# A change to a kernel

A Trainium2 kernel in Tile. Each change is traced through the code before it is run; then its result is given, and at the end why.

## The inputs

From the reference program:

~~~python
D_MODEL = 2048
BATCH = 1
SEQ = 256
DEPTH = 1
CTX_LEN = 256
GRID_W = 64
MIX = D_MODEL
N_GROUPS = 4
GROUP = MIX // N_GROUPS
CHUNK = 64
EPS = 1e-6
GLA_HEADS = 4
GLA_DV = GROUP // GLA_HEADS
GLA_DK = GLA_DV // 2
GLA_LR = 16
GLA_TAU = 16.0
GDN_HEADS = 4
GDN_DK = GROUP // GDN_HEADS
GDN_DV = GDN_DK
CONV_W = 3
RW_HEAD = 64
RW_HEADS = GROUP // RW_HEAD
RW_DECAY_LR = 32
RW_A_LR = 32
RW_GATE_LR = 96
RW_DECAY_SCALE = math.exp(-0.5)
RW_GN_EPS = 64e-5
FFN = -(-(8 * D_MODEL) // (3 * 256)) * 256
PROJ_WIDTHS = (
    GLA_HEADS * GLA_DK, GLA_HEADS * GLA_DK, GROUP, GROUP, GLA_LR,
    3 * GROUP, GROUP, 2 * GDN_HEADS, 2 * GDN_HEADS,
    GROUP, GROUP, GROUP,
    3 * GROUP, RW_DECAY_LR + RW_A_LR, RW_GATE_LR,
)
PROJ = sum(PROJ_WIDTHS)
kernel_name = 'hybrid_parallel_groups_flow_block'
_first_inputs = setup_inputs
_narrow_inputs = setup_inputs
~~~

The reference program's inputs, by name, type and shape:

~~~text
x: float32 [1, 256, 2048]
c: float32 [1, 2048]
ctx: float32 [1, 256, 2048]
c_ctx: float32 [2048]
ada_w: float32 [1, 2048, 12288]
ada_b: float32 [1, 12288]
norm1_g: float32 [1, 2048]
norm2_g: float32 [1, 2048]
w_in: float32 [1, 2048, 6848]
w_out: float32 [1, 2048, 2048]
gla_a_up: float32 [1, 2, 16, 256]
gla_a_b: float32 [1, 2, 256]
gla_norm_g: float32 [1, 128]
gdn_conv: float32 [1, 3, 1536]
gdn_a_log: float32 [1, 2, 4]
gdn_dt_bias: float32 [1, 2, 4]
gdn_norm_g: float32 [1, 128]
sc_conv: float32 [1, 3, 512]
rw_mu_rkv: float32 [1, 2, 1536]
rw_mu_wa: float32 [1, 2, 64]
rw_w0: float32 [1, 2, 512]
rw_w2: float32 [1, 2, 32, 512]
rw_a0: float32 [1, 2, 512]
rw_a2: float32 [1, 2, 32, 512]
rw_g2: float32 [1, 96, 512]
rw_kk: float32 [1, 512]
rw_ka: float32 [1, 512]
rw_rk: float32 [1, 8, 64]
rw_gn_w: float32 [1, 512]
rw_gn_b: float32 [1, 512]
ffn_w_gu: float32 [1, 2048, 11264]
ffn_w_down: float32 [1, 5632, 2048]
final_g: float32 [2048]
~~~

## The kernel

This version passes the check below. Parts that the changes do not touch are left out, as marked.

~~~python
import math
from contextlib import ExitStack
import numpy as np
import concourse.bass as bass
import concourse.tile as tile
from concourse import mybir
from concourse._compat import with_exitstack
F32 = mybir.dt.float32
F32R = mybir.dt.float32r
AF = mybir.ActivationFunctionType
ALU = mybir.AluOpType
PSUM = bass.MemoryType.PSUM
DRAM = bass.MemoryType.DRAM
P = 128
D = 2048
KT = D // P
T = 256
# ... lines 18 to 122 left out
    first = a[:, :, 0:2].transpose(3, 1, 0, 2, 4).reshape(KT * P, KT * 2 * P)
# ... lines 124 to 133 left out
def block_kernel(ctx: ExitStack, tc: tile.TileContext, x, cx, ada_first, ada_later, ada_b, w_in, w_early, w_out,
                 w_gu, w_down, final_g, consts, params, small, out):
    nc = tc.nc
    V, A, G, TE = nc.vector, nc.scalar, nc.gpsimd, nc.tensor
# ... lines 138 to 142 left out
    def mk(pool, shape, tag, bufs=None, dt=F32):
        pool = sub.get(tag[:3], pool) if pool is sub.get("mx") else pool
        return pool.tile(list(shape), dt, tag=tag, name=nm(tag), bufs=bufs)
    def act(o, i, f, scale=1.0, bias=0.0):
        return A.activation(o, i, f, bias=bias, scale=scale)
    def acopy(o, i, scale=None):
        if scale is None:
            A.activation(o, i, AF.Copy)
        else:
            A.activation(o, i, AF.Copy, scale=scale)
    def tt(o, a, b, op, e=None):
        (e or V).tensor_tensor(out=o, in0=a, in1=b, op=op)
    def ts(o, a, s1, op0, s2=None, op1=None, e=None):
        if s2 is None:
            (e or V).tensor_scalar(out=o, in0=a, scalar1=s1, scalar2=None, op0=op0)
        else:
            (e or V).tensor_scalar(out=o, in0=a, scalar1=s1, scalar2=s2, op0=op0, op1=op1)
    def stt(o, a, s, b, op0, op1, e=None):
        (e or V).scalar_tensor_tensor(out=o, in0=a, scalar=s, in1=b, op0=op0, op1=op1)
    def mm(o, l, r, start=True, stop=True):
        return TE.matmul(o, l, r, start=start, stop=stop)
    def bcast(ap, axis, n):
        a = ap.unsqueeze(axis)
        shp = list(a.shape)
        shp[axis] = n
        return a.to_broadcast(shp)
    MUL, ADD, SUB, MIN, MAX = ALU.mult, ALU.add, ALU.subtract, ALU.min, ALU.max
    keep = ctx.enter_context(tc.tile_pool(name="keep", bufs=1))
# ... lines 171 to 173 left out
    ident = mk(keep, [P, P], "ident")
    ones = mk(keep, [P, P], "ones")
# ... lines 176 to 183 left out
    def pc(name, i=0, n=1, lo=0, hi=P):
        return par[lo:hi, POFF[name] + i:POFF[name] + i + n]
# ... lines 186 to 191 left out
    def split(raw, who, pool=None):
# ... lines 193 to 202 left out
    def logsig(o, zin, tmp, lo=0, hi=P, bias=0.0, badd=None):
        act(tmp, zin, AF.Abs, bias=bias)
        act(tmp, tmp, AF.Exp, scale=-1.0)
# ... lines 206 to 211 left out
    def rsqrt(o, i, scale, eps):
        act(o, i, AF.Ln, scale=scale, bias=cst[eps])
        act(o, o, AF.Exp, scale=-0.5)
    gate_dram = mk(dram, [1, D], "gated")
    def ada_pieces(ci, bank_of, tmp):
# ... lines 217 to 228 left out
        def finish():
            ps = st["ps"]
            row = wraw()
            if ci == 2:
                G.memset(row, 0.0)
                for g in range(4):
                    nc.sync.dma_start(row[32 * g:32 * g + 1, :], ada_b[0:1, ci * D + g * 512: ci * D + (g + 1) * 512])
                tt(row, ps, row, ADD)
                for g in range(4):
                    nc.sync.dma_start(gate_dram[0:1, g * 512:(g + 1) * 512], row[32 * g:32 * g + 1, :])
                return
            acopy(row, ps)
            pt = bank_of([P, 4, 4, 32])
            for b in range(4):
                TE.transpose(pt[:, b].rearrange("p a c -> p (a c)"), row[:, b * P:(b + 1) * P], ident)
            t = modB if ci == 3 else modA
            tt(t[:, 2, :].rearrange("p (g b) -> p g b", b=4), pt[:, :, :, 0].rearrange("p b g -> p g b"),
               pc("adab", ci * 16, 16).rearrange("p (g b) -> p g b", b=4), ADD)
            if ci == 4:
                stt(t[:, 2, :], t[:, 2, :], 1.0, pc("n2g", 0, 16), ADD, MUL)
# ... lines 249 to 252 left out
        A.activation(junk, src, AF.Square, accum_out=ss)
# ... lines 254 to 263 left out
    kp = mix.enter_context(tc.tile_pool(name="kp", bufs=1, reuse_waits="tile"))
    C = mk(kp, [P, NCONST - P], "consts")
    sw = mk(kp, [P, 3072], "sw")
# ... lines 267 to 269 left out
    onesbd, istack = cc("onesbd"), cc("istack", 64)
    strict = [cc("strict0", 64), cc("strict1", 64)]
    caus = [cc("caus0"), cc("caus1")]
    dlm = [cc("dl0"), cc("dl1")]
# ... lines 274 to 278 left out
    class Ring:
# ... lines 280 to 286 left out
        def next(self):
            self.i += 1
            return self.t[self.i % len(self.t)]
    bd = [Ring(kp, f"bd{i}_", [P, 4, 2, 64], 1) for i in range(4)]
# ... lines 291 to 299 left out
    with ExitStack() as st:
        s0 = st.enter_context(tc.tile_pool(name="s0", bufs=1))
        ps0 = st.enter_context(tc.tile_pool(name="ps0", bufs=1, space=PSUM))
# ... lines 303 to 322 left out
        def turn(xs, k2):
            pt = mk(ps0, [P, 2, T], "pt", 1)
# ... lines 325 to 329 left out
        with tc.tile_pool(name="s1", bufs=1, reuse_waits="tile") as s1:
# ... lines 331 to 333 left out
        s2 = st.enter_context(tc.tile_pool(name="s2", bufs=1, reuse_waits="tile"))
        acc = [mk(ps0, [P, 2, T], f"acc{i}") for i in range((NE + 1) // 2)]
        done = [open_bank(t.rearrange("p a b -> p (a b)")) for t in acc]
        def first_vectors(kt):
# ... lines 338 to 349 left out
            pm = mk(ps0, [P, 2, 2], "pt", 1)
# ... lines 351 to 369 left out
        for kt in range(KT):
# ... lines 371 to 411 left out
    with mix:
# ... lines 413 to 428 left out
        def put_state(key, t):
            SD[key] = mk(dram, [P, P], "sd_" + "_".join(map(str, key)))
            A.dma_start(SD[key], t)
        def get_state(key, tag):
            t = mk(mx, [P, P], tag, 2)
            nc.sync.dma_start(t, SD[key])
            return t
        pb = mix.enter_context(tc.tile_pool(name="pb", bufs=1, space=PSUM))
        mx = mix.enter_context(tc.tile_pool(name="mx", bufs=1, reuse_waits="tile"))
        sub["mx"] = mx
        cur = ["b"]
        def PB(shape, tag="e"):
            tag = tag if tag == "big" else tag + cur[0]
            return mk(pb, shape, tag, 2 if tag in ("big", "ea") else 1)
# ... lines 443 to 452 left out
        def load_nT():
# ... lines 454 to 463 left out
            for kt in range(KT):
# ... lines 465 to 469 left out
                pt = PB([P, T], "big")
# ... lines 471 to 501 left out
        def t1(tag, bufs=1):
            return mk(mx, [P, T], tag, bufs)
# ... lines 504 to 509 left out
        def fetch(name, i, tag, bufs=1, s=1):
            t = t1(tag, bufs)
            if (s, name, i) in XR:
                nc.sync.dma_start(t, XR[s, name, i])
            else:
                G.tensor_copy(t, HAND[name])
            return t
        def sigmoid(o):
            act(o, o, AF.Exp, scale=-1.0)
            act(o, o, AF.Ln, bias=cst["one"])
            act(o, o, AF.Exp, scale=-1.0)
        def silu_to(o, z, tag):
            tmp = t1(tag, 1)
# ... lines 523 to 534 stand in the diff
                acopy(dq[sl], nL[sl, :, sl])
            dg = mk(mx, [P, 4, 16], iv + "D", 1)
            ts(dg, dq[:, :, 0:16], even, MUL)
            stt(dg, dq[:, :, 16:32], odd, dg, MUL, ADD)
            dx = mk(mx, [P, 4, 15], iv + "d", 1)
            for low, us in groups.items():
                us_ = slice(us[0], us[-1] + 1)
                a, b = (dg[:, us_, 0:15], dg[:, us_, 14::-1]) if low else (dg[:, us_, 1:16], dg[:, us_, 15:0:-1])
                ts(dx[:, us_], b, lo8, MUL)
                stt(dx[:, us_], a, hi8, dx[:, us_], MUL, ADD)
            sel = mk(mx, [P, 4, 8, 15], iv + "R", 1)
            tt(sel, bcast(dx, 2, 8), row8.unsqueeze(1).unsqueeze(3).to_broadcast([P, 4, 8, 15]), MUL)
            pr = PB([P, 480])
# ... lines 548 to 554 stand in the diff
            for st in range(15):
                n = i = 15 - st
# ... lines 557 to 564 stand in the diff
                   blk16.unsqueeze(1).unsqueeze(3).to_broadcast([P, len(us), 8, 16]), MUL)
            nxt = iv + "XT", 1 if len(levels) == 2 and rhs is not None else 2
            XT = mk(mx, [P, 4, P], *nxt)
            pt = PB([P, 4, P], "l")
            for c in range(4):
                TE.transpose(pt[:, c], X[:, c], ident)
            acopy(XT, pt)
            for b in levels:
                last = b == levels[-1]
                Lo = mk(mx, [P, 4, P], iv + "L", 1)
                tt(Lo, nL, bcast(lev[b], 1, 4), MUL)
                if last and rhs is not None:
                    pa = PB([P, 4, w], "l")
                    for c in range(4):
                        mm(pa[:, c], X[:, c], rhs[:, c])
                    a = mk(mx, [P, 4, P], iv + "W", 1)
# ... lines 581 to 587 left out
                    for c in range(4):
                        mm(pa[:, c], X[:, c], g[:, c, :w])
                    acopy(out, pa)
                    return
                pv = PB([P, 4, P], "l")
                for c in range(4):
                    mm(pv[:, c], Lo[:, c], XT[:, c])
                W = mk(mx, [P, 4, P], iv + "W", 1)
                tt(W, pv, idb, ADD)
                px = PB([P, 4, P], "l")
                for c in range(4):
# ... lines 599 to 605 stand in the diff
                    acopy(XTn, pxt)
                    XT = XTn
                acopy(Xn, px)
                X = Xn
            return X
        def smalls(sm):
            cur[0] = "b"
            smd = []
            for d in range(2):
                t = mk(mx, [P, T], f"smd{d}", 2)
                G.memset(t, 0.0)
                smd.append(t)
            V.tensor_copy(smd[0][0:16], sm[0:16])
            for d in range(2):
                t = smd[d]
                ts(t[64:128], sm[64:128], om_mus[64:128, d:d + 1], MUL)
# ... lines 622 to 648 left out
            for c in range(2):
                pt = PB([P, 3, P])
# ... lines 651 to 653 left out
            cum = mk(mx, [P, 2, 4, 2], "gcum", 2)
            beta = mk(mx, [P, 2, 4, 2], "gbeta", 2)
# ... lines 656 to 670 left out
            kes = mk(mx, [P, 2, 4, 2], "gkes", 2)
            tt(kes, end, cum, SUB)
            act(kes, kes, AF.Exp)
            dec = mk(mx, [P, 2, 4, 2], "gdec", 2)
            act(dec, end, AF.Exp)
            nbe = mk(mx, [P, 2, 4, 2], "gnbe", 2)
            act(nbe, cum, AF.Exp)
            nb = mk(mx, [P, 2, 4, 2], "gnb", 2)
# ... lines 679 to 692 left out
        def shift(o, src, col_i, d):
            acopy(o, src, scale=om_mu[:, col_i:col_i + 1])
            mu = pc("mu", col_i)
            if d == 0:
                stt(o[:, 1:], src[:, :T - 1], mu, o[:, 1:], MUL, ADD)
            else:
                stt(o[:, :T - 1], src[:, 1:], mu, o[:, :T - 1], MUL, ADD)
        def c64(ap):
            return ap.rearrange("p (c t) -> p c t", t=64)
        def halves(dst, src, eng):
            for hh in range(2):
                sl = slice(64 * hh, 64 * hh + 64)
                if eng is A:
                    acopy(dst[sl, :, hh, :], src[sl])
                elif eng is G:
# ... lines 708 to 713 stand in the diff
                A.dma_start(Y[i], y)
                return
# ... lines 716 to 732 stand in the diff
                mm(pn, onesbd, sq)
                ri = sq
                rsqrt(ri, pn, 1.0, "eps")
                kk = t1("rw_kk")
# ... lines 737 to 785 stand in the diff
                plv = pl.rearrange("p c (q j) -> p (c q) j", q=2)
                for hh in range(2):
# ... lines 788 to 818 stand in the diff
                for hh in range(2):
                    sl = slice(64 * hh, 64 * hh + 64)
                    tt(KH[sl, :, hh, :], pka[sl, :, 0:64], ka[sl, :, 0:64], ADD)
                if s == 1:
                    Ah = mk(mx, [P, 4, 64], "rw_Ah", 1)
                    tt(Ah, pka[:, :, 64:P], ka[:, :, 64:P], ADD)
                pe = PB([P, 4, w], "l")
                for c in range(4):
                    mm(pe[:, c], kt_[:, c], F[:, c, :w])
                for hh in range(2):
                    sl = slice(64 * hh, 64 * hh + 64)
# ... lines 830 to 839 stand in the diff
                    if n < 3 or s == 0:
                        mm(pS, f2(KH[:, c]), vt[:, c], True, S is None)
                        if S is not None:
                            mm(pS, f2(EB[:, c]), S, False, True)
                    if s == 1:
                        mm(po, vt[:, c], Ah[:, c], True, False)
# ... lines 846 to 876 stand in the diff
                stt(o[:, 1:], z[:, :T - 1], taps[0], o[:, 1:], MUL, ADD)
                stt(o[:, :T - 1], z[:, 1:], taps[2], o[:, :T - 1], MUL, ADD)
            else:
                ov, zv = c64(o), c64(z)
# ... lines 881 to 887 stand in the diff
                o = t1(tag, 1)
                silu_to(o, t, "gd_silu")
                return o
            def l2(t, scale):
                sq = t1("gd_sq", 1)
                act(sq, t, AF.Square)
                pn = PB([P, T])
                mm(pn, ones, sq)
                rsqrt(sq, pn, 1.0, "eps")
                if scale == 1.0:
# ... lines 898 to 1017 stand in the diff
            if s == 1:
                v = mk(mx, [P, 4, 2, 64], "gd_tok", 2)
                for hh in range(2):
                    acopy(v[:, :, hh, :], c64(pvs[hh]))
                q = raw["q"]
                bd = []
                for tag in ("gd_Fb", "gd_Fg"):
                    t = mk(mx, [P, 4, 2, P], tag, 1)
                    G.memset(t, 0.0)
                    tv = t.rearrange("p (u c) h j -> p u c (h j)", u=2)
                    bd += [tv[:, u].rearrange("p c (x h j) -> p (c x) h j", x=2, h=2) for u in range(2)]
                QB, KI, KE, AB = bd
                y = mk(mx, [P, 4, 2, 64], "gd_qe", 1)
                pt = PB([P, 4, P])
                for c in range(4):
                    TE.transpose(pt[:, c], v[:, c].rearrange("p a b -> p (a b)"), ident)
            else:
                v = mk(mx, [P, 2, 2, P], "gd_tok", 2)
                for hh in range(2):
                    acopy(v[:, :, hh, :], pvs[hh].rearrange("p (c t) -> p c t", t=P))
                pt = PB([P, 4, P])
# ... lines 1039 to 1045 stand in the diff
                w0 = 2048 + d * 256 + p * P
                mm(pz, sw[:, w0:w0 + P], sm["smd"][0])
                f, tmp = t1("gd_k"), t1("gd_silu")
                b = pc("ab", d * 2 + p)
                logsig(f, pz, tmp, bias=b, badd=b)
                cum = tmp
                runsum(cum, f, d, z64 if s == 1 else ones[:, 0:1].to_broadcast([P, T]))
                if s == 0:
                    e16 = mk(mx, [P, 1], "gd_e", 2)
                    ts(e16, cum[:, T - 1:T] if d == 0 else cum[:, 0:1], 1.0 / 16, MUL)
                    ke = f
                    act(ke, cum, AF.Exp, scale=-1.0 / 16, bias=e16)
                    tt(ke, ke, k, MUL)
                    pt = PB([P, 2, P])
                    for c in range(2):
                        TE.transpose(pt[:, c], ke[:, c * P:(c + 1) * P], ident)
                    kt_ = mk(mx, [P, 4, P], "gd_dl", 2)
                    acopy(kt_[:, :2], pt)
                    pS = PB([P, 2, P])
# ... lines 1065 to 1067 left out
                    S = mk(mx, [P, P], f"gd_S{d}", 2)
# ... lines 1069 to 1091 left out
                pt = PB([P, 4, P])
                for c in range(4):
                    TE.transpose(pt[:, c], KE[:, c].rearrange("p a b -> p (a b)"), ident)
                kt_ = mk(mx, [P, 4, P], "gd_dl", 2)
                acopy(kt_, pt)
                S = get_state(("gl", p, d), f"gd_S{d}")
                for n, c in enumerate((0, 1, 2, 3) if d == 0 else (3, 2, 1, 0)):
                    pc_ = PB([P, 2, P], "l")
# ... lines 1100 to 1103 left out
                    if n < 3:
                        Sn = mk(mx, [P, P], f"gd_S{d}", 2)
                        stt(Sn, S, last[:, c:c + 1], pc_[:, 1], MUL, ADD)
                        S = Sn
                    yc = y[:, c].rearrange("p h j -> p (h j)")
# ... lines 1109 to 1115 left out
            sq = mk(mx, [P, 512], "gd_tok", 2)
            act(sq, f4(y), AF.Square)
            pn = PB([P, 512], "l")
            mm(pn, ones, sq)
            rsqrt(sq, pn, 1.0 / P, "eps")
            stt(f4(y), f4(y), pc("glag"), sq, MUL, MUL)
            for hh in range(2):
                zg = t1("gd_q")
                silu_to(zg, raw["r"][hh](), "gd_v")
                yo = t1("y_o", 2)
                tt(c64(yo), y[:, :, hh, :], c64(zg), MUL)
                put_y(2 * p + hh, yo)
        def short_conv(t, nHL):
            cc_ = t1("xs", 2)
            acopy(cc_, pcol(nHL, "c_c", t))
            pr = t1("xs", 2)
# ... lines 1132 to 1153 stand in the diff
                raw.update(q=fetch("g_q", p, "gd_rq"),
                           r=[lambda hh=hh: fetch("g_r", 2 * p + hh, ("gd_rv", "gd_c")[hh]) for hh in range(2)])
            gla(p, s, raw, sms[s])
        def park(names, s=1):
            for n, i in names:
                spill(nHL, n, i, s)
        rws = ExitStack()
        for key, name, stack in (("gd_", "gd", mix), ("ivb", "ivb", mix), ("iva", "iva", rws), ("rw_", "rw", rws)):
            sub[key] = stack.enter_context(tc.tile_pool(name=name, bufs=1, reuse_waits="tile"))
        dkv = ("d_k", "d_v")
# ... lines 1164 to 1166 left out
        first = {n: fetch(n, 0, t, b, 0) for n, t, b in
                 (("r_k", "rw_kraw", 2), ("r_v", "rw_vraw", 2), ("d_k", "gd_rk", 1), ("d_v", "gd_rv", 1))}
        hand.close()
        rings = rws.enter_context(tc.tile_pool(name="rings", bufs=1, reuse_waits="tile"))
        bdLM = Ring(rings, "bdLM", [P, 4, 2, 2, 64], 2)
        bdKh = Ring(rings, "bdKh", [P, 4, 2, 64], 1)
        bdE = Ring(rings, "bdE", [P, 4, 2, 64], 1)
# ... lines 1174 to 1176 left out
        rg = None
        for tok in ORDER:
            st, _, ofs = tok.partition(":")
            with tc.high_priority(offset=int(ofs)) if ofs else ExitStack():
                c, low = int(st[-1]), st[:2].lower()
# ... lines 1182 to 1188 left out
                elif low == "xx":
                    if c == 0:
                        nHL = load_nT()
                        smx = t1("rgate")
                        acopy(smx, proj(nHL, ("small", 0)))
                    else:
                        sms[1] = smalls(smx)
                        prg = pcol(nHL, "r_g", 0)
                        rg, tmp = t1("rgate"), t1("gd_k")
                        logsig(rg, prg, tmp)
                        act(rg, rg, AF.Exp)
                elif low == "ff":
                    for f in feed:
                        f()
                    del feed[:]
# ... lines 1204 to 1215 stand in the diff
        for j in range(2):
            nc.sync.dma_start(h1[:, j], x[j * P:(j + 1) * P, :])
        g2 = mk(yp, [P, D], "g2")
        gate_bc(0, g2)
        for i in (12, 13, 14, 15, 4, 5, 6):
            yr = mk(yp, [P, T], "yr", 3)
            nc.sync.dma_start(yr, Y[i])
            acopy(yH[i], yr)
            tt(yL[i], yr, yH[i].bitcast(F32), SUB)
        ss = [mk(yp, [P, 4], f"ss{j}", 1) for j in range(2)]
# ... lines 1226 to 1243 left out
        cur[0] = "a"
# ... lines 1245 to 1257 left out
        cur[0] = "b"
        rB = mk(yp, [P, T], "yr", 3)
        acopy(rB, token_scale(ss, "l", lambda: mk(yp, [P, T], "yr", 3)))
        cur[0] = "a"
        for k2 in range(KT // 2):
            pt = PB([P, 2, T], ("big", "l", "big", "e", "e")[k2 % 5])
# ... lines 1264 to 1280 left out
    ps2 = ctx.enter_context(tc.tile_pool(name="ps2", bufs=1, space=PSUM, reuse_waits="tile"))
# ... lines 1282 to 1286 left out
        kt, q = divmod(i, 4)
        raw = mk(narrow[0], [P, 512], "wraw", narrow[3])
# ... lines 1289 to 1295 left out
    for f in range(FT):
# ... lines 1297 to 1300 left out
        pg = [mk(ps2, [P, 2, T], "acc", 8) for _ in range(2)]
# ... lines 1302 to 1333 left out
        sl = slice(q * 512, (q + 1) * 512)
# ... lines 1335 to 1338 left out
    for b in range(4):
        sl = slice(b * 512, (b + 1) * 512)
        acc = [mk(ps2, [P, 512], "acc", 8) for _ in range(2)]
        kept = []
        for k2 in range(FT // 2):
# ... lines 1344 to 1351 left out
            for j, (k2, wh, wl) in [(j, w) for j in range(2) for w in kept] if len(kept) == 4 else \
                    [(j, (k2, wh, wl)) for j in range(2)] if not tail else ():
                for k in range(2):
                    kt, cs = 2 * k2 + k, slice(k * 512, (k + 1) * 512)
# ... lines 1356 to 1364 left out
        V.tensor_reduce(out=r, in_=ss[j], axis=mybir.AxisListType.X, op=ADD)
# ... lines 1366 to 1398 left out
~~~

## The check

Each version is built for the chip and then run in the instruction-level simulator with its race detector on. The run must end, and the outputs must be finite and agree with the reference within bounds. A version can fail by a data race, a semaphore race, a deadlock, NaN or inf, wrong values, a read of memory that it has not written, or a refusal by the build. The simulator fills memory that was never written with NaN and refuses most reads of bytes that still belong to an earlier tile. Tile gives a tile its slot at its first write; tiles of one tag take their slots in the order in which the code first writes them, while other ready work may be reordered; a deadlock over slots is found when the kernel is built.

## Change 1, to the kernel above

~~~diff
--- before.py
+++ after.py
@@ -523,12 +523,14 @@
             ts(tmp, z, -87.0, MAX)
             sigmoid(tmp)
             tt(o, z, tmp, MUL)
-        def inverse(nL, levels, lowers, rhs=None, out=None, w=P):
-            iv = "iv" + cur[0]
-            idb = bcast(ident, 1, 4)
+        def unit_groups(lowers):
             groups = {}
             for u, low in enumerate(lowers):
                 groups.setdefault(low, []).append(u)
+            return groups
+        def small_inverses(nL, lowers):
+            iv = "iv" + cur[0]
+            groups = unit_groups(lowers)
             dq = mk(mx, [P, 4, 32], iv + "Q", 1)
             for q in range(4):
                 sl = slice(32 * q, 32 * q + 32)
@@ -548,7 +550,7 @@
             mm(pr, ones16, sel.rearrange("p u i j -> p (u i j)"))
             bc_ = mk(mx, [P, 4, 8, 15], iv + "C", 1)
             acopy(bc_.rearrange("p u i j -> p (u i j)"), pr)
-            Xc = mk(mx, [P, 4, 16], iv + "Xc", 1)
+            Xc = mk(mx, [P, 4, 16], iv + "Xc", 2)
             for low, us in groups.items():
                 G.tensor_copy(Xc[:, us[0]:us[-1] + 1], bcast(id16 if low else id16r, 1, len(us)))
             w_ = mk(mx, [P, 4, 16], iv + "w", 1)
@@ -557,8 +559,12 @@
                 e = bc_[:, :, st, 0:n] if i >= 8 else bc_[:, :, i, 14:14 - n:-1]
                 tt(w_[:, :, 0:n], e, Xc[:, :, i:i + 1].to_broadcast([P, 4, n]), MUL)
                 tt(Xc[:, :, 0:n], Xc[:, :, 0:n], w_[:, :, 0:n], ADD)
+            return Xc
+        def inverse(nL, Xc, levels, lowers, rhs=None, out=None, w=P):
+            iv = "iv" + cur[0]
+            idb = bcast(ident, 1, 4)
             X = mk(mx, [P, 4, P], iv + "X", 2)
-            for low, us in groups.items():
+            for low, us in unit_groups(lowers).items():
                 us_ = slice(us[0], us[-1] + 1)
                 tt(X[:, us_].rearrange("p u (b c) -> p u b c", c=16),
                    bcast(Xc[:, us_] if low else Xc[:, us_, ::-1], 2, 8),
@@ -599,7 +605,7 @@
                     mm(px[:, c], W[:, c], X[:, c])
                 Xn = mk(mx, [P, 4, P], iv + "X", 2)
                 if not last and (rhs is None or b != levels[-2]):
-                    pxt = PB([P, 4, P], "big")
+                    pxt = PB([P, 4, P])
                     for c in range(4):
                         mm(pxt[:, c], X[:, c], W[:, c])
                     XTn = mk(mx, [P, 4, P], *nxt)
@@ -708,6 +714,16 @@
                     ts(dst[sl, :, hh, :], src[sl], 1.0, MUL, e=G)
                 else:
                     V.tensor_copy(dst[sl, :, hh, :], src[sl])
+        rest = dict(a=None, b=None)
+        def in_parts(stream, front, mid, back):
+            front()
+            finish(stream)
+            mid()
+            rest[stream] = back
+        def finish(stream):
+            if rest[stream]:
+                rest[stream]()
+                rest[stream] = None
         yt = []
         def put_y(i, y):
             if not yt:
@@ -716,17 +732,14 @@
             acopy(yt[0][i], y)
             tt(yt[1][i], y, yt[0][i].bitcast(F32), SUB)
         def rwkv(p, s, raw, sm):
-            cur[0] = "a"
-            kraw, vraw = raw["k"], raw["v"]
-            if s == 1:
-                rraw = raw["r"]
-                bonus = t1("rw_bonus", 1)
-                y = t1("rw_y")
-            for d in range(2):
+            com = {}
+            def front(d, v):
+                cur[0] = "a"
+                if d == 0:
+                    com.update(raw())
                 cu, a = rw_gates(p, d, sm)
-                k, v = t1("rw_k"), t1("rw_v")
-                shift(k, kraw, d * 12 + 4 + p, d)
-                shift(v, vraw, d * 12 + 8 + p, d)
+                k = t1("rw_k")
+                shift(k, com["k"], d * 12 + 4 + p, d)
                 sq = t1("rw_sq")
                 act(sq, k, AF.Square, scale=pc("kk", p))
                 pn = PB([P, T])
@@ -737,49 +750,26 @@
                 stt(kk, k, pc("kk", p), ri, MUL, MUL)
                 km = ri
                 ts(km, a, pc("ka", p), MUL, om_ka[:, p:p + 1], ADD, e=G)
-                kp_ = t1("rw_kp")
+                kp_ = v["kp"] = t1("rw_kp")
                 tt(kp_, k, km, MUL)
                 akk = t1("rw_akk")
                 tt(akk, a, kk, MUL, e=G)
-                ep = mk(mx, [P, 4, 65], "rw_ep", 1)
+                ep = v["ep"] = mk(mx, [P, 4, 65], "rw_ep", 1)
                 lo = 1 if d == 0 else 0
                 V.memset(ep[:, :, (0 if d == 0 else 64):(1 if d == 0 else 65)], math.exp(RW_M))
                 act(ep[:, :, lo:lo + 64], c64(cu), AF.Exp, scale=-RW_S, bias=cst["m"])
                 em = t1("rw_em")
                 act(em, cu, AF.Exp, scale=RW_S, bias=cst["nm"])
-                dcol = mk(mx, [P, 4], "rw_dcol", 4)
+                dcol = v["dcol"] = mk(mx, [P, 4], "rw_dcol", 4)
                 ts(dcol, ep[:, :, 64 if d == 0 else 0], math.exp(-RW_M), MUL)
-                KK, NB, KB, VB, LM, KH, EB = (r.next() for r in (*bd, bdLM, bdKh, bdE))
+                KK, LM = bd[0].next(), bdLM.next()
+                v.update(KK=KK, LM=LM)
                 for hh in range(2):
                     sl = slice(64 * hh, 64 * hh + 64)
                     tt(KK[sl, :, hh, :], c64(kk)[sl], ep[sl, :, 1 - lo:65 - lo], MUL)
-                BK = mk(mx, [P, 4, 2, 64], "rw_BK", 1)
+                BK = v["BK"] = mk(mx, [P, 4, 2, 64], "rw_BK", 1)
                 stt(BK[:, :, 0, :], c64(akk), -1.0, c64(em), MUL, MUL)
                 tt(BK[:, :, 1, :], c64(kp_), c64(em), MUL)
-                halves(NB, BK[:, :, 0, :], V)
-                halves(KB, BK[:, :, 1, :], V)
-                halves(VB, c64(v), A)
-                if s == 1:
-                    r = t1("rw_r")
-                    shift(r, rraw, d * 12 + p, d)
-                    IR = mk(mx, [P, 4, 2, 64], "rw_IR", 1)
-                    G.tensor_copy(IR[:, :, 0, :], bcast(istack, 1, 4))
-                    tt(IR[:, :, 1, :], c64(r), ep[:, :, lo:lo + 64], MUL)
-                    rk = t1("rw_sq")
-                    stt(rk, r, pc("rk", p), kp_, MUL, MUL)
-                    pr = PB([P, T])
-                    mm(pr, onesbd, rk)
-                    if d == 0:
-                        tt(bonus, pr, v, MUL)
-                    else:
-                        tt(rk, pr, v, MUL)
-                        tt(bonus, bonus, rk, ADD, e=G)
-                f2 = lambda ap: ap.rearrange("p a b -> p (a b)")
-                pv = PB([P, 4, P])
-                for c in range(4):
-                    TE.transpose(pv[:, c], f2(VB[:, c]), ident)
-                vt = mk(mx, [P, 4, P], "rw_vt", 2)
-                acopy(vt, pv)
                 pl = PB([P, 4, P])
                 for c in range(4):
                     mm(pl[:, c], f2(KK[:, c]), f2(BK[:, c]))
@@ -788,31 +778,67 @@
                     sl = slice(64 * hh, 64 * hh + 64)
                     tt(LM[sl, :, :, hh, :].rearrange("p c q j -> p (c q) j"), plv[sl],
                        bcast(strict[d][sl], 1, 8), MUL)
-                nL = LM[:, :, 0].rearrange("p c h j -> p c (h j)")
+                v["nL"] = LM[:, :, 0].rearrange("p c h j -> p c (h j)")
+                v["Xc"] = small_inverses(v["nL"], [d == 0] * 4)
+            def mid(d, v):
+                cur[0] = "a"
+                lo = 1 if d == 0 else 0
+                KK, BK = v["KK"], v["BK"]
+                NB, KB, VB = (r.next() for r in bd[1:])
+                vv = t1("rw_v")
+                shift(vv, com["v"], d * 12 + 8 + p, d)
+                halves(NB, BK[:, :, 0, :], V)
+                halves(KB, BK[:, :, 1, :], V)
+                halves(VB, c64(vv), A)
+                if s == 1:
+                    r = t1("rw_r")
+                    shift(r, com["r"], d * 12 + p, d)
+                    IR = v["IR"] = mk(mx, [P, 4, 2, 64], "rw_IR", 1)
+                    G.tensor_copy(IR[:, :, 0, :], bcast(istack, 1, 4))
+                    tt(IR[:, :, 1, :], c64(r), v["ep"][:, :, lo:lo + 64], MUL)
+                    rk = t1("rw_sq")
+                    stt(rk, r, pc("rk", p), v["kp"], MUL, MUL)
+                    pr = PB([P, T])
+                    mm(pr, onesbd, rk)
+                    if d == 0:
+                        com["bonus"] = t1("rw_bonus")
+                        tt(com["bonus"], pr, vv, MUL)
+                    else:
+                        tt(rk, pr, vv, MUL)
+                        tt(com["bonus"], com["bonus"], rk, ADD, e=G)
+                pv = PB([P, 4, P])
+                for c in range(4):
+                    TE.transpose(pv[:, c], f2(VB[:, c]), ident)
+                v["vt"] = mk(mx, [P, 4, P], "rw_vt", 1)
+                acopy(v["vt"], pv)
                 pk = PB([P, 4, P])
                 for c in range(4):
                     TE.transpose(pk[:, c], f2(KK[:, c]), ident)
-                kt_ = mk(mx, [P, 4, P], "rw_kt", 2)
-                acopy(kt_, pk)
-                w = P if s == 1 else 64
-                def turned(t, tag):
-                    pt, o = PB([P, 4, P]), mk(mx, [P, 4, P], tag, 2 if tag == "rw_na" else 1)
+                v["kt"] = mk(mx, [P, 4, P], "rw_kt", 1)
+                acopy(v["kt"], pk)
+                for t, tag in ((NB, "rw_na"), (KB, "rw_ka")):
+                    pt, o = PB([P, 4, P]), mk(mx, [P, 4, P], tag, 1)
                     for c in range(4):
                         if s == 1:
-                            mm(pt[:, c], f2(t[:, c]), f2(IR[:, c]))
+                            mm(pt[:, c], f2(t[:, c]), f2(v["IR"][:, c]))
                         else:
                             TE.transpose(pt[:, c], f2(t[:, c]), ident)
                     if s == 1:
                         tt(o, pt, bcast(caus[d], 1, 4), MUL)
-                        return o
-                    for hh in range(2):
-                        sl = slice(64 * hh, 64 * hh + 64)
-                        acopy(o[sl, :, :64], pt[sl, :, sl])
-                    return o
-                na = turned(NB, "rw_na")
-                ka = turned(KB, "rw_ka")
+                    else:
+                        for hh in range(2):
+                            sl = slice(64 * hh, 64 * hh + 64)
+                            acopy(o[sl, :, :64], pt[sl, :, sl])
+                    v[tag] = o
+            def back(d, v):
+                cur[0] = "a"
+                w = P if s == 1 else 64
+                LM, na, ka, kt_, vt = v["LM"], v["rw_na"], v["rw_ka"], v["kt"], v["vt"]
+                KH, EB = bdKh.next(), bdE.next()
+                if s == 1 and d == 0:
+                    com["y"] = t1("rw_y")
                 F = mk(mx, [P, 4, P], "rw_F", 1)
-                inverse(nL, (16, 32), [d == 0] * 4, na[:, :, :w], F[:, :, :w], w)
+                inverse(v["nL"], v["Xc"], (16, 32), [d == 0] * 4, na[:, :, :w], F[:, :, :w], w)
                 pka = PB([P, 4, w], "l")
                 for c in range(4):
                     mm(pka[:, c], LM[:, c, 1].rearrange("p h j -> p (h j)"), F[:, c, :w])
@@ -830,10 +856,10 @@
                     tt(EB[sl, :, hh, :], pe[sl, :, 0:64], bcast(istack[sl], 1, 4), ADD)
                 if s == 1:
                     Q = mk(mx, [P, 4, 64], "rw_Q", 1)
-                    tt(Q, pe[:, :, 64:P], IR[:, :, 1, :], ADD)
+                    tt(Q, pe[:, :, 64:P], v["IR"][:, :, 1, :], ADD)
                 S = get_state(("rw", p, d), f"rw_S{d}") if s == 1 else None
                 order = (0, 1, 2, 3) if d == 0 else (3, 2, 1, 0)
-                yc = c64(y) if s == 1 else None
+                yc = c64(com["y"]) if s == 1 else None
                 for n, c in enumerate(order):
                     pc_ = PB([P, 64 + P], "l")
                     po, pS = pc_[:, :64], pc_[:, 64:]
@@ -846,31 +872,38 @@
                         mm(po, S, Q[:, c], False, True)
                     if n < 3 or s == 0:
                         S = mk(mx, [P, P], f"rw_S{d}", 2)
-                        ts(S, pS, dcol[:, c:c + 1], MUL)
+                        ts(S, pS, v["dcol"][:, c:c + 1], MUL)
                     if s == 1 and d == 0:
                         acopy(yc[:, c], po)
                     elif s == 1:
                         tt(yc[:, c], yc[:, c], po, ADD)
                 if s == 0:
                     put_state(("rw", p, d), S)
-            if s == 0:
-                return
-            pm = PB([P, T], "l")
-            mm(pm, onesbd, y)
-            stt(y, pm, -1.0 / 64, y, MUL, ADD)
-            q = t1("rw_sq")
-            act(q, y, AF.Square)
-            pm = PB([P, T], "l")
-            mm(pm, onesbd, q)
-            rsqrt(q, pm, 1.0 / 64, "gneps")
-            tt(y, y, q, MUL)
-            ts(y, y, pc("gnw", p), MUL, pc("gnb", p), ADD)
-            tt(y, y, bonus, ADD, e=G)
-            pg = PB([P, T], "l")
-            mm(pg, sw[:, 2560 + p * P:2560 + (p + 1) * P], raw["g"])
-            yo = t1("y_o", 2)
-            tt(yo, y, pg, MUL)
-            put_y(12 + p, yo)
+                elif d == 1:
+                    finale()
+            def finale():
+                y = com["y"]
+                pm = PB([P, T], "l")
+                mm(pm, onesbd, y)
+                stt(y, pm, -1.0 / 64, y, MUL, ADD)
+                q = t1("rw_q2")
+                act(q, y, AF.Square)
+                pm = PB([P, T], "l")
+                mm(pm, onesbd, q)
+                rsqrt(q, pm, 1.0 / 64, "gneps")
+                tt(y, y, q, MUL)
+                ts(y, y, pc("gnw", p), MUL, pc("gnb", p), ADD)
+                tt(y, y, com["bonus"], ADD, e=G)
+                pg = PB([P, T], "l")
+                mm(pg, sw[:, 2560 + p * P:2560 + (p + 1) * P], com["g"])
+                yo = t1("y_o", 2)
+                tt(yo, y, pg, MUL)
+                put_y(12 + p, yo)
+            def f2(ap):
+                return ap.rearrange("p a b -> p (a b)")
+            for d in range(2):
+                v = {}
+                in_parts("a", *(lambda part=part, d=d, v=v: part(d, v) for part in (front, mid, back)))
         def conv(o, z, taps, s):
             acopy(o, z, scale=taps[1])
             if s == 0:
@@ -881,7 +914,8 @@
                 stt(ov[:, :, 1:], zv[:, :, :63], taps[0], ov[:, :, 1:], MUL, ADD)
                 stt(ov[:, :, :63], zv[:, :, 1:], taps[2], ov[:, :, :63], MUL, ADD)
         def gdn(h, s, raw, sm):
-            cur[0] = "b"
+            com = {}
+            lowers = [True, True, False, False]
             def cvs(ps, ti, tag):
                 t = t1("gd_c", 1)
                 conv(t, ps, [pc("conv", tap * 12 + ti * 4 + h) for tap in range(3)], s)
@@ -898,120 +932,141 @@
                     tt(t, t, sq, MUL)
                 else:
                     stt(t, t, scale, sq, MUL, MUL)
-            k = cvs(raw["k"], 1, "gd_k")
-            v = cvs(raw["v"], 2, "gd_v")
-            l2(k, 1.0)
-            if s == 1:
-                q = cvs(raw["q"], 0, "gd_q")
+            def decays():
+                pbc = PB([P, 2, T])
+                for d in range(2):
+                    r = d * 4 + h
+                    mm(pbc[:, d], ident[:, 32 + r:33 + r].to_broadcast([P, P]), sm["smd"][d])
+                return pbc
+            def front():
+                cur[0] = "b"
+                com.update(raw())
+                k = cvs(com["k"], 1, "gd_k")
+                v = cvs(com["v"], 2, "gd_v")
+                l2(k, 1.0)
+                tok = mk(mx, [P, 4, P], "gd_tok", 2)
+                pt = PB([P, 4, P])
+                for c in range(2):
+                    TE.transpose(pt[:, c], k[:, c * P:(c + 1) * P], ident)
+                    TE.transpose(pt[:, 2 + c], v[:, c * P:(c + 1) * P], ident)
+                acopy(tok, pt)
+                pk = PB([P, 2, P])
+                for c in range(2):
+                    sl = slice(c * P, (c + 1) * P)
+                    mm(pk[:, c], k[:, sl], k[:, sl])
+                kk = mk(mx, [P, 2, P], "gd_kk", 1)
+                V.tensor_copy(kk, pk)
+                pbc = decays()
+                dl = mk(mx, [P, 4, P], "gd_dl", 2)
+                for d in range(2):
+                    for c in range(2):
+                        cs = sm["cum"][:, d, h, c:c + 1]
+                        V.scalar_tensor_tensor(out=dl[:, d * 2 + c], in0=pbc[:, d, c * P:(c + 1) * P], scalar=cs,
+                                               in1=dlm[d], op0=SUB, op1=SUB)
+                act(dl, dl, AF.Exp, scale=-1.0)
+                for d in range(2):
+                    for c in range(2):
+                        u = d * 2 + c
+                        stt(dl[:, u], kk[:, c], sm["nb"][:, d, h, c:c + 1], dl[:, u], MUL, MUL)
+                com.update(kn=k, tok=tok, nL=dl, Xc=small_inverses(dl, lowers))
+            def mid():
+                cur[0] = "b"
+                tok = com["tok"]
+                R = com["R"] = mk(mx, [P, 4, 2, P], "gd_R", 1)
+                for d in range(2):
+                    for c in range(2):
+                        u = d * 2 + c
+                        ts(R[:, u, 0], tok[:, c], sm["kes"][:, d, h, c:c + 1], MUL, e=G)
+                if s == 0:
+                    return
+                k = com["kn"]
+                q = cvs(com["q"], 0, "gd_q")
                 l2(q, P ** -0.5)
-            tok = mk(mx, [P, 4, P], "gd_tok", 2)
-            pt = PB([P, 4, P])
-            for c in range(2):
-                TE.transpose(pt[:, c], k[:, c * P:(c + 1) * P], ident)
-                TE.transpose(pt[:, 2 + c], v[:, c * P:(c + 1) * P], ident)
-            acopy(tok, pt)
-            pk = PB([P, 4, P])
-            for c in range(2):
-                sl = slice(c * P, (c + 1) * P)
-                mm(pk[:, c], k[:, sl], k[:, sl])
-                if s == 1:
-                    mm(pk[:, 2 + c], k[:, sl], q[:, sl])
-            kq = mk(mx, [P, 4, P], "gd_kq", 1)
-            nq = 4 if s == 1 else 2
-            V.tensor_copy(kq[:, :nq], pk[:, :nq])
-            pbc = PB([P, 2, T])
-            for d in range(2):
-                r = d * 4 + h
-                mm(pbc[:, d], ident[:, 32 + r:33 + r].to_broadcast([P, P]), sm["smd"][d])
-            dl = mk(mx, [P, 4, P], "gd_dl", 2)
-            R = mk(mx, [P, 4, 2, P], "gd_R", 1)
-            for d in range(2):
+                pk = PB([P, 2, P])
                 for c in range(2):
-                    cs = sm["cum"][:, d, h, c:c + 1]
-                    V.scalar_tensor_tensor(out=dl[:, d * 2 + c], in0=pbc[:, d, c * P:(c + 1) * P], scalar=cs,
-                                           in1=dlm[d], op0=SUB, op1=SUB)
-            act(dl, dl, AF.Exp, scale=-1.0)
-            if s == 1:
+                    sl = slice(c * P, (c + 1) * P)
+                    mm(pk[:, c], k[:, sl], q[:, sl])
+                kq = mk(mx, [P, 2, P], "gd_kq", 1)
+                V.tensor_copy(kq, pk)
+                pbc = decays()
                 for d in range(2):
                     for c in range(2):
                         cs = sm["cum"][:, d, h, c:c + 1]
                         stt(R[:, d * 2 + c, 1], pbc[:, d, c * P:(c + 1) * P], cs, atm[d], SUB, ADD)
                 act(R[:, :, 1], R[:, :, 1], AF.Exp)
-                qe = mk(mx, [P, 2, T], "gd_qe", 1)
+                qe = com["qe"] = mk(mx, [P, 2, T], "gd_qe", 1)
                 act(qe, pbc, AF.Exp)
                 tt(qe, qe, bcast(q, 1, 2), MUL, e=G)
-            nL = dl
-            w = 2 * P if s == 1 else P
-            for d in range(2):
-                for c in range(2):
-                    u = d * 2 + c
-                    stt(nL[:, u], kq[:, c], sm["nb"][:, d, h, c:c + 1], dl[:, u], MUL, MUL)
-                    ts(R[:, u, 0], tok[:, c], sm["kes"][:, d, h, c:c + 1], MUL, e=G)
+                for d in range(2):
+                    tt(R[:, 2 * d:2 * d + 2, 1], kq, R[:, 2 * d:2 * d + 2, 1], MUL)
+            def back():
+                cur[0] = "b"
+                tok, R = com["tok"], com["R"]
+                w = 2 * P if s == 1 else P
+                X = inverse(com["nL"], com["Xc"], (16, 32, 64), lowers)
+                Fb = mk(mx, [P, 4, 2, P], "gd_Fb", 1)
+                Fg = mk(mx, [P, 4, 2, P], "gd_Fg", 1)
+                EQ = mk(mx, [P, 4, 2, P], "gd_R", 1)
+                for d in range(2):
+                    pf = PB([P, 2, 2, P], "l")
+                    for c in range(2):
+                        u = d * 2 + c
+                        mm(pf[:, c].rearrange("p a b -> p (a b)")[:, :w], X[:, u],
+                           R[:, u].rearrange("p a b -> p (a b)")[:, :w])
+                    for c in range(2):
+                        u = d * 2 + c
+                        src = pf[:, c].rearrange("p a b -> p (a b)")[:, :w]
+                        acopy(Fb[:, u].rearrange("p a b -> p (a b)")[:, :w], src, scale=sm["beta"][:, d, h, c:c + 1])
+                        ts(Fg[:, u].rearrange("p a b -> p (a b)")[:, :w], src, sm["nbe"][:, d, h, c:c + 1], MUL)
+                    pe = PB([P, 2, 2, P])
+                    for c in range(2):
+                        u = d * 2 + c
+                        mm(pe[:, c].rearrange("p a b -> p (a b)")[:, :w], tok[:, c],
+                           Fg[:, u].rearrange("p a b -> p (a b)")[:, :w])
+                    for c in range(2):
+                        u = d * 2 + c
+                        stt(EQ[:, u, 0], ident, sm["dec"][:, d, h, c:c + 1], pe[:, c, 0], MUL, ADD)
+                        if s == 1:
+                            tt(EQ[:, u, 1], pe[:, c, 1], com["qe"][:, d, c * P:(c + 1) * P], ADD)
                 if s == 1:
-                    tt(R[:, 2 * d:2 * d + 2, 1], kq[:, 2:4], R[:, 2 * d:2 * d + 2, 1], MUL)
-            X = inverse(nL, (16, 32, 64), [True, True, False, False])
-            Fb = mk(mx, [P, 4, 2, P], "gd_Fb", 1)
-            Fg = mk(mx, [P, 4, 2, P], "gd_Fg", 1)
-            EQ = mk(mx, [P, 4, 2, P], "gd_R", 1)
-            for d in range(2):
-                pf = PB([P, 2, 2, P], "l")
-                for c in range(2):
-                    u = d * 2 + c
-                    mm(pf[:, c].rearrange("p a b -> p (a b)")[:, :w], X[:, u],
-                       R[:, u].rearrange("p a b -> p (a b)")[:, :w])
-                for c in range(2):
-                    u = d * 2 + c
-                    src = pf[:, c].rearrange("p a b -> p (a b)")[:, :w]
-                    acopy(Fb[:, u].rearrange("p a b -> p (a b)")[:, :w], src, scale=sm["beta"][:, d, h, c:c + 1])
-                    ts(Fg[:, u].rearrange("p a b -> p (a b)")[:, :w], src, sm["nbe"][:, d, h, c:c + 1], MUL)
-                pe = PB([P, 2, 2, P], "big")
-                for c in range(2):
-                    u = d * 2 + c
-                    mm(pe[:, c].rearrange("p a b -> p (a b)")[:, :w], tok[:, c],
-                       Fg[:, u].rearrange("p a b -> p (a b)")[:, :w])
-                for c in range(2):
-                    u = d * 2 + c
-                    stt(EQ[:, u, 0], ident, sm["dec"][:, d, h, c:c + 1], pe[:, c, 0], MUL, ADD)
-                    if s == 1:
-                        tt(EQ[:, u, 1], pe[:, c, 1], qe[:, d, c * P:(c + 1) * P], ADD)
-            if s == 1:
-                y = mk(mx, [P, 2, P], "gd_y", 1)
-            for d in range(2):
-                S = get_state(("gd", h, d), f"gd_S{d}") if s == 1 else None
-                for n, c in enumerate((0, 1) if d == 0 else (1, 0)):
-                    u = d * 2 + c
-                    pc_ = PB([P, 2, P], "l")
-                    go = s == 0 or n == 0
-                    if go:
-                        mm(pc_[:, 1], Fb[:, u, 0], tok[:, 2 + c], True, S is None)
-                        if S is not None:
-                            mm(pc_[:, 1], EQ[:, u, 0], S, False, True)
-                    if s == 1:
-                        mm(pc_[:, 0], tok[:, 2 + c], Fb[:, u, 1], True, False)
-                        mm(pc_[:, 0], S, EQ[:, u, 1], False, True)
-                    if go:
-                        S = mk(mx, [P, P], f"gd_S{d}", 2)
-                        acopy(S, pc_[:, 1])
-                    if s == 1 and d == 0:
-                        V.tensor_copy(y[:, c], pc_[:, 0])
-                    elif s == 1:
-                        tt(y[:, c], y[:, c], pc_[:, 0], ADD)
+                    y = mk(mx, [P, 2, P], "gd_y", 1)
+                for d in range(2):
+                    S = get_state(("gd", h, d), f"gd_S{d}") if s == 1 else None
+                    for n, c in enumerate((0, 1) if d == 0 else (1, 0)):
+                        u = d * 2 + c
+                        pc_ = PB([P, 2, P], "l")
+                        go = s == 0 or n == 0
+                        if go:
+                            mm(pc_[:, 1], Fb[:, u, 0], tok[:, 2 + c], True, S is None)
+                            if S is not None:
+                                mm(pc_[:, 1], EQ[:, u, 0], S, False, True)
+                        if s == 1:
+                            mm(pc_[:, 0], tok[:, 2 + c], Fb[:, u, 1], True, False)
+                            mm(pc_[:, 0], S, EQ[:, u, 1], False, True)
+                        if go:
+                            S = mk(mx, [P, P], f"gd_S{d}", 2)
+                            acopy(S, pc_[:, 1])
+                        if s == 1 and d == 0:
+                            V.tensor_copy(y[:, c], pc_[:, 0])
+                        elif s == 1:
+                            tt(y[:, c], y[:, c], pc_[:, 0], ADD)
+                    if s == 0:
+                        put_state(("gd", h, d), S)
                 if s == 0:
-                    put_state(("gd", h, d), S)
-            if s == 0:
-                return
-            y = y.rearrange("p c t -> p (c t)")
-            sq = t1("gd_sq", 1)
-            act(sq, y, AF.Square)
-            pn = PB([P, T], "l")
-            mm(pn, ones, sq)
-            rsqrt(sq, pn, 1.0 / P, "eps")
-            stt(y, y, pc("gdng"), sq, MUL, MUL)
-            zg = t1("gd_q")
-            silu_to(zg, raw["z"](), "gd_silu")
-            yo = t1("y_o", 2)
-            tt(yo, y, zg, MUL)
-            put_y(4 + h, yo)
+                    return
+                y = y.rearrange("p c t -> p (c t)")
+                sq = t1("gd_sq", 1)
+                act(sq, y, AF.Square)
+                pn = PB([P, T], "l")
+                mm(pn, ones, sq)
+                rsqrt(sq, pn, 1.0 / P, "eps")
+                stt(y, y, pc("gdng"), sq, MUL, MUL)
+                zg = t1("gd_q")
+                silu_to(zg, com["z"](), "gd_silu")
+                yo = t1("y_o", 2)
+                tt(yo, y, zg, MUL)
+                put_y(4 + h, yo)
+            in_parts("b", front, mid, back)
         def gla(p, s, raw, sm):
             cur[0] = "b"
             k, pvs = raw["k"], raw["v"]
@@ -1039,7 +1094,7 @@
                 for c in range(2):
                     for hh in range(2):
                         TE.transpose(pt[:, c * 2 + hh], v[:, c, hh], ident)
-            vt = mk(mx, [P, 4, P], "gd_kq", 1)
+            vt = mk(mx, [P, 4, P], "gd_vt", 1)
             V.tensor_copy(vt, pt)
             for d in range(2):
                 pz = PB([P, T])
@@ -1132,22 +1187,27 @@
             tt(pr, pcol(nHL, "c_h", t), cc_, MUL)
             o = cc_
             conv(o, pr, [pc("scconv", tap * 4 + t) for tap in range(3)], 1)
-            yo = t1("y_o", 2)
+            yo = t1("sc_y", 2)
             tt(yo, pcol(nHL, "c_b", t), o, MUL)
             put_y(8 + t, yo)
         def rw(p, s):
-            raw = (dict(k=first["r_k"], v=first["r_v"]) if p + s == 0 else
-                   dict(k=fetch("r_k", p, "rw_kraw", 2, s), v=fetch("r_v", p, "rw_vraw", 2, s)))
-            if s == 1:
-                raw.update(r=fetch("r_r", p, "rw_rraw", 1), g=rg)
+            def raw():
+                got = (dict(k=first["r_k"], v=first["r_v"]) if p + s == 0 else
+                       dict(k=fetch("r_k", p, "rw_kraw", 2, s), v=fetch("r_v", p, "rw_vraw", 2, s)))
+                if s == 1:
+                    got.update(r=fetch("r_r", p, "rw_rraw", 1), g=rg)
+                return got
             rwkv(p, s, raw, sms[s])
         def gd(h, s):
-            raw = (dict(k=first["d_k"], v=first["d_v"]) if h + s == 0 else
-                   dict(k=fetch("d_k", h, "gd_rk", 1, s), v=fetch("d_v", h, "gd_rv", 1, s)))
-            if s == 1:
-                raw.update(q=fetch("d_q", h, "gd_rq"), z=lambda: fetch("d_z", h, "gd_rk"))
+            def raw():
+                got = (dict(k=first["d_k"], v=first["d_v"]) if h + s == 0 else
+                       dict(k=fetch("d_k", h, "gd_rk", 1, s), v=fetch("d_v", h, "gd_rv", 1, s)))
+                if s == 1:
+                    got.update(q=fetch("d_q", h, "gd_rq"), z=lambda: fetch("d_z", h, "gd_rk"))
+                return got
             gdn(h, s, raw, sms[s])
         def gl(p, s):
+            finish("b")
             raw = dict(k=fetch("g_k", p, "gd_rk", 1, s),
                        v=[fetch("g_v", 2 * p + hh, ("gd_rv", "gd_c")[hh], 1, s) for hh in range(2)])
             if s == 1:
@@ -1204,12 +1264,14 @@
                 elif low == "sc":
                     short_conv(c, nHL)
                 elif low == "yy":
+                    finish("a")
                     rws.close()
                     yp = mix.enter_context(tc.tile_pool(name="yp", bufs=1, reuse_waits="tile"))
                     yH, yL = ([mk(yp, [P, T], f"y{n}{i}", 1, F32R) for i in range(16)] for n in "HL")
                     yt += [yH, yL]
                 else:
                     dict(gd=gd, rw=rw, gl=gl)[low](c, s)
+        finish("b")
         nscope.close()
         post = ctx.enter_context(tc.tile_pool(name="post", bufs=1, side="right", reuse_waits="tile"))
         h1 = mk(post, [P, 2, D], "h1")
~~~

### Trace

**Step 1. Inventory.**
- Inversion split: `small_inverses` returns `Xc` (tag `iv?Xc`, now 2 buffers), and `inverse` takes it as an argument.
- `pxt` moves from "big" to `e`+cur.
- `in_parts`/`finish` are new. They hold one pending `back` per stream.
- `rwkv` is cut into front/mid/back. `rw_vt`, `rw_kt` and `rw_na` drop to 1 buffer. `rw_q2` is new. Ring calls move.
- `gdn` is cut the same way. `gd_kk` is new, `gd_kq` is halved, and `pe` moves to the `e` tag.
- `gla`: `vt` uses tag `gd_vt`. `short_conv`: `yo` uses tag `sc_y`.
- `rw`/`gd`: `raw` becomes a function. `gl` calls `finish("b")`.
- Main loop: "yy" calls `finish("a")` only, and `finish("b")` stands after the loop.

**Step 2. Execution order.** For stream a the sequence is front(0), mid(0), front(1), back(0), mid(1), front(next), back(1), and so on. A tile from a front that a back reads must survive one later front. A tile from a mid must survive only to its own back, `bonus` apart.

**Step 3. Do the rwkv front tiles survive?** `LM` comes from `bdLM`, which has two tiles. front(1) takes the other one, and front(2) returns to the first after back(0). `Xc` has two slots and each front takes one. `rw_dcol` has 4. `ep`, `kp`, `BK` and `KK` have one buffer each, but their last reads are in mid(d), before front(d+1). Of the front tiles, back(d) reads only `LM`, `Xc` and `dcol`. These lifetimes fit.

**Step 4. Do the rwkv mid tiles survive?** `rw_na`, `rw_ka`, `rw_kt`, `rw_vt` and `rw_IR` are rewritten in mid(d+1), which follows back(d). `com["v"]` is read in mid(1), before the next `raw()`. `bonus` is written in mid(0) and read in `finale`, which precedes the next unit's mid(0). `y` is first written in back(0), and the next `y` comes after `finale`. `rw_sq` is front scratch in the next unit, and `finale` uses `rw_q2` instead, so the two do not meet.

**Step 5. gdn lifetimes.** back(h) reads `gd_tok` (2), `gd_dl` as nL (2), `Xc` (2), `gd_R` (1) and `gd_qe` (1). front(h+1) writes one `gd_tok`, one `gd_dl` and one `Xc`, so second slots exist. `gd_R` and `gd_qe` are rewritten in mid(h+1), after back(h). The new `kn` in `gd_k` must outlive back(h), which uses `gd_sq`, `gd_q`, `gd_silu` and `gd_rk` but not `gd_k`. The `z` fetch takes `gd_rk` after front(h+1)'s conv has read its k there. No slot cycle appears.

**Step 6. PSUM with `pe` on `eb` (1 buffer).** The PE order is pf0 (`lb`), pe0 (`eb`), pf1 (`lb`), pe1 (`eb`). `EQ` shares the single `gd_R` slot with `R`, so the first EQ write waits for pf1, the last read of `R`. pf1 waits for the copies of pf0 into `Fb` and `Fg`, which precede EQ in code. pe1 waits for EQ to drain pe0. The chain pf0, copies, pf1, EQ0, pe1 is acyclic. For `pxt`, `eb` is free after the earlier front's copies, and `px` sits in `lb`. Each such tile is 4*128*4 = 2048 bytes, one bank.

**Step 7. Values in the gdn split.** The kk and kq products are now computed separately. `nL` uses `kk[:, c]`, and `R[...,1]` multiplies by `kq` of shape [P,2,P], which matches `R[:, 2d:2d+2, 1]`. For s = 0, mid returns before `R[:, :, 1]` is written, and back uses w = P, so only the half `[u,0]` is read.

**Step 8. States and closures.** For `rwkv` and `gdn`, `put_state` for s = 0 runs in a delayed back, but each `get_state` of the same stream there is in a later back. `gl` finishes stream b first. The lambdas bind `part`, `d` and `v` as defaults. `smalls` uses two-buffer tiles, so an s = 0 back delayed across "xx" still has its own `sm` tiles.

**Step 9. Does a delayed back cross "yy"?** `put_y` switches on `yt`. While `yt` is empty it does `A.dma_start(Y[i], y); return`. After "yy" runs `yt += [yH, yL]`, it writes `yt[0][i]` and `yt[1][i]` directly. For stream a, "yy" runs `finish("a")` before `yt` is filled, so Y[15] is written to DRAM. For stream b, "yy" finishes nothing.

**Step 10. Following that for h = 0, 1, 2, 3.** After the loop, the unchanged code is `for i in (12, 13, 14, 15, 4, 5, 6): ... nc.sync.dma_start(yr, Y[i])`. In the passing kernel, exactly those outputs had to be in Y, so gd0, gd1 and gd2 with s = 1 run before "yy". Indices 7, 0 to 3 and 8 to 11 are absent from the reload, so gd3 and both gl with s = 1 run after "yy". No hunk changes ORDER.
- gd0's back runs in gd1 at the latest, so Y[4] is written.
- gd1's back runs in gd2 at the latest, so Y[5] is written.
- gd2's back stays in `rest["b"]` until the next gd, gl or final `finish("b")`. By the list, the next s = 1 one is after "yy".

So `put_y(6, yo)` meets a filled `yt` and writes `yH[6]` and `yL[6]`. `Y[6]` gets no write. The reload then reads `Y[6]` and overwrites `yH[6]` and `yL[6]` with it.

**Step 11. Could something flush gd2 in between?** Only a context (s = 0) GD or GL token placed between gd2 and "yy" could. ORDER is left out, so this cannot be excluded, but no printed line suggests it. A race is not needed for the fault, because no writer of `Y[6]` exists.

**Step 12. Remaining places.** `gd_vt` adds 2 KiB, `gd_kk` plus the halved `gd_kq` add nothing net, and `sc_y` adds 2 KiB. The three reduced rw tags free 6 KiB in a pool closed at "yy". The total cannot be formed from the printed lines. The new GpSimd operands are SBUF tiles, as the Trainium skill's rule that GpSimd cannot touch PSUM requires; `tt(qe, qe, bcast(q,...), e=G)` is one of them.

**Step 13. Weighing.** The lifetimes inside the streams hold. The fault met first is the DMA from `Y[6]`, a part of the DRAM tile `Y` whose only writer was diverted by the delay past "yy". It holds on every schedule unless a hidden token flushes stream b. The forecast is a read of never-written memory, with NaN in the output as its consequence if the read is let through.

Verdict before the run: it reads memory that it has not written, or goes out of bounds (chance of passing: 23 in 100).

### Result

The version produced NaN or inf.

~~~text
NonfiniteError: Yd_221_1405 has 32768 nan elements, 100%
~~~

## Trying a fix

Step 10 found this fault: 32768 is P times T, one whole `Y[i]`, and 100% NaN fits a `Y[6]` that nobody stored. `Yd_221_1405` is likely `Y`, read at `Y[6]`. Stream b must be finished before `yt` fills; this also keeps the reload list valid.

~~~diff
--- before.py
+++ after.py
@@ -1266,4 +1266,5 @@
                 elif low == "yy":
                     finish("a")
+                    finish("b")
                     rws.close()
                     yp = mix.enter_context(tc.tile_pool(name="yp", bufs=1, reuse_waits="tile"))
~~~

Every output whose token stands before "yy" now reaches `put_y` while `yt` is empty, so the reload finds `Y[4]`, `Y[5]` and `Y[6]` stored. No tile or buffer is added, and the other delayed backs stay delayed. The flush leaves `cur[0]` at "b", which may move later tiles to other PSUM tags. A value error or race hidden by the NaN remains possible, but the traced lifetimes hold, so a pass is likely. Chance of passing: 85 in 100.

The patched version passed the check.

The pass confirms that running the pending stream b `back` before `yt` fills ends the NaN; the patched version was not run on a chip. The patch cures the fault and gives up one overlap: that `back` no longer follows the next `front`. The cause's "must be finished" is too strong: if the part read is `Y[6]`, which rests on the left-out ORDER, dropping 6 from the reload list would also serve, though no run tested that.

## Why change 1 failed

The rule comes from the code: a tile that is reloaded must have been stored. `put_y` stores only while `yt` is empty, and the reload list is fixed for outputs finished by then. In the first kernel gdn ended with its own `put_y`, before "yy", and that protected the reload. A chip run would be harmed too: by the code nothing writes that `Y[i]`, and the stale contents would overwrite the right `yH[i]` and `yL[i]`.

The trace in hindsight. Step 10 decided the case, and step 13 forecast a never-written read with NaN as its consequence; the message reports the NaN.

Step 12 is false in "The new GpSimd operands are SBUF tiles ... `tt(qe, qe, bcast(q,...), e=G)` is one of them": that line stood in the kernel before the change with the same operands.

Steps 10 and 11 rested on the left-out ORDER: that gd2 is the pending unit, and that no token flushes stream b before "yy". The result settles the second; it leaves the index likely. The patched version, which differs from the failing one only by `finish("b")`, settles the slot, PSUM and space doubts of steps 3 to 6 and 12 for the simulator.

To carry over. When a change defers the tail of a unit into a stored closure, list each mode switch that the tail consults, here `yt`, and check it for every stream, not only the one whose pool closes there: either the pending tail runs before the switch, or the later code takes its output from where the tail puts it after the switch.
